# A change to a kernel

A Trainium2 kernel in raw Bass. Each change is traced through the code before it is run; then its result is given, and at the end why.

## The inputs

From the reference program:

~~~python
D_MODEL = 1024
BATCH = 1
SEQ = 256
DEPTH = 1
HEAD_DIM = 64
DSA_GROUPS = ((128, 1), (512, 4), (2048, 16))
DSA_HEADS_PER_GROUP = 4
DSA_HEADS = DSA_HEADS_PER_GROUP * len(DSA_GROUPS)
MOBA_HEADS = 8
MOBA_BLOCK = 256
MOBA_TOPK = 3
MOBA_Q_CHUNK = 64
D_FF = ((8 * D_MODEL // 3 + 127) // 128) * 128
DSA_WIDTH = DSA_HEADS * HEAD_DIM
MOBA_WIDTH = MOBA_HEADS * HEAD_DIM
DSA_OUT = DSA_HEADS_PER_GROUP * HEAD_DIM
IN_WIDTH = 3 * DSA_WIDTH + 3 * MOBA_WIDTH + 2 * D_MODEL
EPS = 1e-6
NEG = -1e30
f32 = jnp.float32
DEPTH_2 = 2
N_Q_A = 16
N_KV_A = 2
GROUP_A = N_Q_A // N_KV_A
WINDOW = 128
BLOCK = 128
N_H_B = 16
ROT_DIM = HEAD_DIM // 4
ROPE_THETA = 500000.0
D_FF_2 = -(-8 * D_MODEL // (3 * 256)) * 256
N_MIXERS = 2
N_A = (DEPTH_2 + 1) // 2
N_B = DEPTH_2 // 2
QKV_A = (N_Q_A + 2 * N_KV_A) * HEAD_DIM
QKV_B = 3 * N_H_B * HEAD_DIM
_drawn_inputs = setup_inputs
def setup_inputs(seed=0):
    out = dict(first_inputs(seed))
    for name, value in second_inputs(seed + 1).items():
        if name != "x":
            out[name + "_2"] = value
    return out
def setup_inputs(seed=0):
    import zlib
    import numpy as np
    out = dict(_drawn_inputs(seed))
    spreads = {}
    factors = {'norm_ffn1': 5.695,
     'norm_mix': 6.612,
     'norm_ffn2': 7.26,
     'norm_final': 2.768,
     'ada_b_2': 3.764,
     'norm1_g_2': 4.204,
     'q_norm_a_2': 8.0,
     'k_norm_a_2': 8.0,
     'sinks_a_2': 32.297,
     'norm2_g_2': 6.08}
    for name, (base, spread) in spreads.items():
        noise = np.random.default_rng([zlib.crc32(name.encode()), seed]).standard_normal(out[name].shape)
        drawn = base * np.exp(spread * noise) if base else spread * noise
        out[name] = __import__('jax').numpy.asarray(drawn.astype(out[name].dtype))
    for name, factor in factors.items():
        out[name] = (out[name] * factor).astype(out[name].dtype)
    return out
~~~

## The kernel

This version passes the check below. Parts that the changes do not touch are left out, as marked.

~~~python
from contextlib import ExitStack
import numpy as np
import concourse.bass as bass
from concourse import mybir
P = 128
S = 256
D = 1024
KD = D // P
FF = 2816
KF = FF // P
HD = 64
EPS = 1e-6
CH = 8
CW = CH * P
RAW = 6
RING = 7
HS = S + 64
FAR = 1e33
NEG = -1e30
ALU = mybir.AluOpType
ACT = mybir.ActivationFunctionType
F32 = mybir.dt.float32
F32R = mybir.dt.float32r
EXP_LN_SET = 6
# ... lines 25 to 31 stand in the diff
HEADS_A = 12
HEADS_B = 8
SLOPE_A = [2.0 ** (-8.0 * (h + 1) / HEADS_A) for h in range(HEADS_A)]
SLOPE_B = [2.0 ** (-8.0 * (h + 1) / HEADS_B) for h in range(HEADS_B)]
def by_output(outs, K, group, late):
    head, rest = outs[:group], outs[group:]
    order = [(o, k) for o in head for k in range(K - late)]
    order += [(o, k) for k in range(K - late, K) for o in head]
    return order + [(o, k) for o in rest for k in range(K)]
def in_groups(outs, *groups):
    order, a = [], 0
    for n in groups:
        order += [(o, k) for k in range(KD) for o in outs[a:a + n]]
        a += n
    return order + [(o, k) for o in outs[a:] for k in range(KD)]
def ffn_order(n):
    outs = [(f"{w}{n}", f) for f in range(KF) for w in ("gate", "up")]
    return in_groups(outs, 4, 4, 4) if n > 1 else in_groups(outs, 4)
def down_order(n):
    return by_output([(f"down{n}", m) for m in range(KD)], KF, 4, 2)
MIX1_OUTS = ([("ka", i) for i in range(6)] + [("va", i) for i in (0, 2, 4)] + [("qa", i) for i in (0, 2, 4, 1, 3, 5)]
             + [("kb", 0), ("vb", 0), ("qb", 0), ("kb", 1), ("qb", 1), ("kb", 2), ("vb", 2), ("qb", 2), ("kb", 3), ("qb", 3)]
             + [(w, i) for i in range(KD) for w in ("ga", "gb")])
def mix1_order():
    order = by_output(MIX1_OUTS[:6], KD, 3, KD)
    for w, i in MIX1_OUTS[6:]:
        pair = (0, 1) if w[0] == "v" else (0,)
        order += [((w, i + n), k) for k in range(KD) for n in pair]
    return order
def up_order():
    return [o for m in range(KD) for o in by_output([("upa", m)], 2, 0, 0) + by_output([("upb", m)], 4, 0, 0)]
MIX2_OUTS = [("k2", 0), ("v2", 0)] + [("q2", i) for i in range(KD)]
MIX3_OUTS = [(w, i) for i in range(KD) for w in ("k3", "v3", "q3")]
def heads_order(name):
    groups = (0, 1, 2, 3), (4, 5), (6, 7)
    order = [((name, m), k) for ks in (range(0, 3), range(3, LATE)) for group in groups for k in ks for m in group]
    return order + [((name, m), k) for m in range(KD) for k in range(LATE, KD)]
STAGES = (("ffn0", ffn_order(0)), ("down0", down_order(0)), ("mix1", mix1_order()), ("up", up_order()),
          ("wout", by_output([("wout", m) for m in range(KD)], KD, 4, KD)),
          ("ffn1", ffn_order(1)), ("down1", down_order(1)), ("mix2", in_groups(MIX2_OUTS, 3)), ("wo2", heads_order("wo2")),
          ("ffn2", ffn_order(2)), ("down2", down_order(2)), ("mix3", in_groups(MIX3_OUTS, 3)), ("wo3", heads_order("wo3")),
# ... lines 73 to 79 stand in the diff
    assert _n % CH == 0
    _n += len(_order)
LAST = {o: i for i, (o, k) in enumerate(TILES)}
FIRST = {o: i for i, (o, k) in reversed(list(enumerate(TILES)))}
PAIRED = ("va", "vb")
MARKS, END, CHUNK_END = set(), {}, []
for _o, _i in LAST.items():
    MARKS.add(_i + 1 if _o[0] in PAIRED and _o[1] % 2 == 0 else _i)
MARKS |= set(range(CH - 1, len(TILES), CH))
_rank = {i: n + 1 for n, i in enumerate(sorted(MARKS))}
for _o, _i in LAST.items():
    END[_o] = _rank[_i + 1 if _o[0] in PAIRED and _o[1] % 2 == 0 else _i]
CHUNK_END = [_rank[c * CH + CH - 1] for c in range(NW)]
NA = 2 * 6 * KD
def stream_order():
    seq, n = [], 0
    for c in range(NW):
        seq.append(("w", c))
        due = sum(share * min(max(c - a, 0), b - a) / (b - a) for a, b, share in ADA_SPANS)
        while n < min(NA, int(due + 1e-6)):
            seq.append(("a", n))
            n += 1
    assert n == NA
    return seq
SEQ = stream_order()
AT = {x: s for s, x in enumerate(SEQ)}
VEC = {}
for _name, _n in (("g_ffn1", 8), ("g_mix", 8), ("g_ffn2", 8), ("g_fin", 8), ("n1", 16), ("n2", 16), ("adab", 96),
                  ("gq", 1), ("gqp", 1), ("gk", 1), ("gkp", 1), ("sink", 16)):
# ... lines 109 to 142 left out
def part_count(c):
    return c + 1 + HALVED
# ... lines 145 to 150 left out
SQUARES = [2 if s == 3 else 1 for s in range(7)]
def square_no(s, m, i):
    return KD * sum(SQUARES[:s]) + m * SQUARES[s] + i + 1
def sum_no(s, m, i):
    return (KD - 1) * sum(SQUARES[:s]) + (m - 1) * SQUARES[s] + i + 1
PARTED = (0, 1, 2, 5)
def part_no(s):
    return sum(i in PARTED for i in range(s + 1))
NORMED = (4, 6)
RAW_F = 4
COLS_F, COLS_AT = 3, 48
def row_no(s, m, anew=False):
    return KD * sum(2 if i in NORMED else 1 for i in range(s)) + (KD if anew else 0) + m + 1
def anew_no(s, m):
    return KD * sum(i in NORMED for i in range(s)) + m + 1
SCALED1 = {o: n + 1 for n, o in enumerate(o for o in MIX1_OUTS if o[0] not in PAIRED)}
VALUED1 = {o: n + 1 for n, o in enumerate(o for o in MIX1_OUTS if o[0] in PAIRED)}
BASE1 = {"qa": 0, "ka": 0, "va": 0, "qb": 6, "kb": 6, "vb": 6}
UNITS = [(jp, g) for jp in range(2) for g in range(3)] + [(None, p) for p in range(4)]
SCORED = (15, 16, 18, 22, 23, 24, 30, 32, 34, 36)
TURNED = (21, 22, 23, 27, 28, 29, 32, 34, 36, 38)
VALUES = (22, 23, 24, 28, 29, 30, 34, 36, 38, 40)
BIASES = 3
BIAS_OF = [((3, SLOPE_B[2 * g + hh]) if jp is None else (g, SLOPE_A[4 * g + 2 * jp + hh])) for jp, g in UNITS for hh in range(2)]
DOWN_AT = {11: (0, 1, 2, 3), 14: (4,), 17: (5,), 20: (6,)}
WOUT_AT = {4: (0, 1, 2, 3), 5: (4,), 6: (5,), 7: (6,)}
WO2_AT = {7: (0, 1)}
MERGE_AT = {1: (0,), 2: (1,), 3: (2, 3), 4: (4,), 5: (5,)}
FFN_OFF = (0, 2, 2, 2)
SCALE_AT = [{**{t: (t // 2 - 1,) for t in range(10, 44, 2)}, **first}
            for first in ({6: (0,), 7: (1,), 8: (2,), 9: (3,)}, {5: (0, 1), 6: (2,), 8: (3,)}, {4: (0, 1), 8: (2,), 9: (3,), 10: (), 12: (4,), 13: (5,)})]
FFN_S = (0, 2, 4, 6)
SUM_AT = (53, 16, 20, 12, 22, 15, 23)
NUDGED = {7: -4, 217: -4, 315: -4}
assert all(c % RING == (RING - 1 if o > 0 else 0) and -16 <= o <= 16 for c, o in NUDGED.items())
ROWS_AT = {4: (6, 8), 6: (6, 8)}
LATE_AT = 17056
RES = ("down0", "wout", "down1", "wo2", "down2", "wo3", "down3")
def two_blocks(nc: bass.Bass, x_in, stream, ada, con_in, c_in, pos_in, out):
    with ExitStack() as ctx:
        def sb(name, shape, dt=F32, scope=ctx):
            return scope.enter_context(nc.sbuf_tensor(name, shape, dt))
        def sem(name):
            return ctx.enter_context(nc.semaphore(name))
        raw = sb("raw", [P, RAW, CW])
        whi = sb("whi", [P, RING * CW + 32], F32R)
        sb("gap_w", [P, 32])
        wlo = sb("wlo", [P, RING * CW + 32], F32R)
        sb("gap_v", [P, 32])
        vx = sb("vx", [P, NVEC + KD * S])
        vec = vx[:, 0:NVEC]
        x = vx[:, NVEC:].rearrange("p (m t) -> p m t", m=KD)
        sb("gap_h", [P, 8])
        hhi = sb("hhi", [P, KD, HS], F32R)
        hlo = sb("hlo", [P, KD, HS], F32R)
        con = sb("con", [P, NCON])
        cond = sb("cond", [P, D])
        mod = sb("mod", [P, 2, 6 * KD])
        gmod = sb("gmod", [P, 2, 2, KD])
        gfin = sb("gfin", [P, KD])
        shift = sb("shift", [P, 2, 2, KD, 2])
        onesr = sb("onesr", [P, P], F32R)
        Rb = sb("Rb", [P, S])
        R1 = sb("R1", [P, S])
# ... lines 215 to 220 left out
        ps = ctx.enter_context(nc.psum_tensor("ps", [P, 8, 512], F32))
# ... lines 222 to 281 left out
        first_in = [sem(f"first_in{i}") for i in range(2 * HALVED)]
        x_part = [sem(f"x_part{i}") for i in range(len(X_PARTS) - 1)]
        cond_in, pos_in_sem, con_all, stored = (sem(n) for n in ("cond_in", "pos_in", "con_all", "stored"))
        hi_done, lo_done, gemm, ada_done = (sem(n) for n in ("hi_done", "lo_done", "gemm", "ada_done"))
# ... lines 286 to 304 left out
        def ring(w, c, a=0, b=CW):
            o = c % RING * CW + 16 + NUDGED.get(c, 0)
            return w[:, o + a:o + b]
# ... lines 308 to 338 left out
            return (((5, 0, 1, 2) if r == 3 else (0, 1, 2, 3))[m // 2], m % 2 * S)
        def gu_pair(n, f):
            return 2 * ((FFN_OFF[n] + f) % 4)
        def scaled_no(n, f):
            return (n * KF if n < 2 else 2 * KF + RAW_F * (n - 2)) + f + 1
        def rs_area(s):
            if s == 0:
                return ps[:, 0, S:2 * S]
            return ps[:, 2 * ((FFN_OFF[s // 2] + 3) % 4) + 1 if s % 2 == 0 else 7, :]
        def mix1_bank(o):
            n = MIX1_OUTS.index(o)
            return n if n < 6 else (n - 6) % 3
        def mix2_bank(o):
            return (0, 1, 5, 3, 4, 6, 0, 1, 5, 0)[MIX2_OUTS.index(o)]
        def mix3_bank(o):
            n = MIX3_OUTS.index(o)
            return (5, 6)[n - 3] if n in (3, 4) else n % 3
        def tokens(tt):
            return slice(P * tt, P + 2 * P * tt)
        block = ctx.enter_context(nc.Block())
        @block.sync
        def _(e):
            def load_x(i):
                a, b = (NVEC + X_PARTS[i] * S if i else 0), NVEC + X_PARTS[i + 1] * S
                e.dma_start(vx[:, a:b], x_in[:, a:b]).then_inc(x_part[i], 16)
            load_x(0)
            for s, (kind, n) in enumerate(SEQ):
                slot = s % RAW
                if s < HALVED:
# ... lines 368 to 375 stand in the diff
                        if kind0 == "w":
                            e.wait_ge(lo_done, part_count(n0))
# ... lines 378 to 385 stand in the diff
                    e.dma_start(con[:], con_in).then_inc(con_all, 16)
                    e.dma_start(pos[:], pos_in).then_inc(pos_in_sem, 16)
            for m in range(KD):
                e.wait_ge(x_new, 6 * KD + m + 1)
                e.dma_start(out[m * P:(m + 1) * P, :], x[:, m, :]).then_inc(stored, 16)
            e.wait_ge(stored, 16 * KD)
        def landed(e, s):
            slot = s % RAW
            e.wait_ge(raw_in[slot], 16 * (s // RAW + (slot >= HALVED)))
        @block.tensor
        def _(e):
            at = [0]
            def tiles(upto, begin, operand):
                while at[0] < upto:
                    i = at[0]
                    o, kt = TILES[i]
                    c, j = divmod(i, CH)
                    bank = begin(o, i == FIRST[o])
                    r_hi, r_lo = operand(o, kt)
                    if j == 0:
                        e.wait_ge(hi_done, part_count(c))
                    if o[0] in PAIRED:
                        wh, wl = (ring(w, c, j * P, (j + 2) * P) for w in (whi, wlo))
                        for tt in range(2):
                            b, x_hi, x_lo = bank[:, tt * S:tt * S + S], r_hi[:, tt * P:tt * P + P], r_lo[:, tt * P:tt * P + P]
                            e.matmul(b, x_hi, wh, start=kt == 0 and tt == 0, stop=False, skip_group_check=True)
                            if j == 0 and tt == 0:
                                e.wait_ge(lo_done, part_count(c))
                            e.matmul(b, x_hi, wl, start=False, stop=False, skip_group_check=True)
                            mm = e.matmul(b, x_lo, wh, start=False, stop=kt == KD - 1, skip_group_check=True)
                        at[0] = i + 2
                    else:
                        wh, wl = (ring(w, c, j * P, (j + 1) * P) for w in (whi, wlo))
                        shared = o[0] in ("wo2", "wo3") and o[1] % 2 == 1
                        e.matmul(bank, wh, r_hi, start=i == FIRST[o] and not shared, stop=False, skip_group_check=True)
                        e.matmul(bank, wh, r_lo, start=False, stop=False, skip_group_check=True)
                        if j == 0:
                            e.wait_ge(lo_done, part_count(c))
                        mm = e.matmul(bank, wl, r_hi, start=False, stop=i == LAST[o], skip_group_check=True)
                        at[0] = i + 1
                    if at[0] - 1 in MARKS:
                        mm.then_inc(gemm, 1)
            def normed(s, n, anew=False):
                seen = set()
                def operand(o, kt):
# ... lines 431 to 436 left out
                    return hhi[:, kt, 0:n], hlo[:, kt, 0:n]
                return operand
            def sums(s):
                n, bank = SQUARES[s], rs_area(s)
                if s in PARTED:
                    if s == 0:
                        e.wait_ge(onesr_ok, 1)
                    e.wait_ge(sr_hi, part_no(s))
                    e.matmul(bank[:, 0:S], onesr[:], sr[:, 0, :], start=True, stop=False, skip_group_check=True)
                    e.wait_ge(sr_lo, part_no(s))
                    e.matmul(bank[:, 0:S], onesr[:], sr[:, 1, :], start=False, stop=True, skip_group_check=True).then_inc(rs_sum, 1)
                else:
                    e.wait_ge(ss_done, sum_no(s, KD - 1, n - 1))
                    for i in range(n):
                        mm = e.matmul(bank[:, i * S:(i + 1) * S], k("ones"), ss[i][:], start=True, stop=True, skip_group_check=True)
                    mm.then_inc(rs_sum, 1)
            def root_columns():
                e.wait_ge(rb_done, 2)
                for tt in range(2):
                    mm = e.matmul(ps[:, 7, tt:tt + 1], Rb[:, tt * P:(tt + 1) * P], k("ident", 0, 1), start=True, stop=True, skip_group_check=True)
                mm.then_inc(rt_sum, 1)
                e.wait_ge(rt_sum, 1)
            def first_chunks():
                outs = [o for o, kt in TILES[:4]]
                for kt in range(2 * HALVED):
                    e.wait_ge(h_hi, row_no(0, kt))
                    e.wait_ge(h_lo, row_no(0, kt))
                    e.wait_ge(hi_done, kt + 1)
                    banks = [ps[:, gu_pair(0, f) + (w[0] == "u"), 0:S] for w, f in outs]
                    c, j = divmod(4 * kt, CH)
                    for i, bank in enumerate(banks):
                        wh = ring(whi, c, (j + i) * P, (j + i + 1) * P)
                        e.matmul(bank, wh, hhi[:, kt, 0:S], start=kt == 0, stop=False, skip_group_check=True)
# ... lines 470 to 478 stand in the diff
                def begin(o, new):
                    w, f = o
                    up = w[0] == "u"
                    if new:
                        if f >= 4 and not up:
                            if n < 2 or f < RAW_F + 4:
                                e.wait_ge(gu_scaled, scaled_no(n, f - 4))
                            else:
                                e.wait_ge(hid_f, n * KF + f - 3)
                        if f == 3 and up and n:
                            e.wait_ge(rb_done, s + 1)
                        if n == 2 and f == 0 and up:
                            e.wait_ge(x_new, (s - 1) * KD + 2)
                    return ps[:, gu_pair(n, f) + up, 0:S + 2 if f < RAW_F and n > 1 or f == COLS_F and n == 0 else S]
                operand = normed(s, S + 2 if n > 1 else S)
                if n == 0:
                    first_chunks()
                    tiles(COLS_AT, begin, operand)
                    e.wait_ge(cols_ok, 1)
                    rows = operand
                    def operand(o, kt):
                        rows(o, kt)
                        return (hhi[:, kt, 0:S + 2], hlo[:, kt, 0:S + 2]) if o[1] == COLS_F else rows(o, kt)
                tiles(c0 + SUM_AT[s], begin, operand)
                sums(s)
                if n > 1:
                    tiles(c0 + 8 * CH, begin, operand)
                    operand = normed(s, S, True)
                tiles(c0 + 44 * CH, begin, operand)
            def down(n):
                c0 = C0[f"down{n}"] * CH
# ... lines 510 to 525 left out
                tiles(c0 + 22 * CH, begin, operand)
            def turn(dst, src, n):
                for j in range(n):
                    mm = e.transpose(dst[:, j * P:(j + 1) * P], src(j), k("ident"))
                return mm
            def times_values(pT, value, first, last):
                bank = ps[:, 7, :]
                for tt, cols in enumerate((slice(0, S), slice(P, S))):
                    for hh in range(2):
                        mm = e.matmul(bank[HD * hh:HD * hh + HD, cols], value(tt, hh), pT(hh)[:, S * tt:S + P * tt],
                                      start=first and tt == 0, stop=last and tt == 1, skip_group_check=True)
                return mm
            def mix1():
                c0 = C0["mix1"] * CH
                operand = normed(1, S)
                def begin(o, new):
# ... lines 542 to 550 left out
                    bank = mix1_bank(MIX1_OUTS[n])
                    return ps[:, bank, :] if o[0] in PAIRED else ps[:, bank, 0:S]
                def upto(tick, tile=0):
                    tiles(c0 + tick * CH + tile, begin, operand)
                def scores(u):
# ... lines 556 to 560 left out
                    for part in range(2):
                        for hh in range(2):
                            half = slice(HD * hh, HD * hh + HD)
                            mm = e.matmul(ps[:, 3 + hh, P * part:P + 2 * P * part], q1[half, i, P * part:P * part + P], k1[half, i, 0:P + P * part],
                                          start=True, stop=True, skip_group_check=True)
                    mm.then_inc(s1_done, 1)
                def keys_first(u):
# ... lines 568 to 571 left out
                    for hh in range(2):
                        for j in range(3):
                            mm = e.transpose(ps[:, 6 - hh, j * P:(j + 1) * P], sA[:, hh, g % 2 if jp is None else g, j * P:(j + 1) * P], k("ident"))
                    mm.then_inc(t1_done, 1)
# ... lines 576 to 584 left out
                upto(0, SUM_AT[1])
# ... lines 586 to 597 left out
            def up():
# ... lines 599 to 612 left out
                tiles((C0["up"] + 6) * CH, begin, operand)
            def wout():
# ... lines 615 to 626 left out
                tiles((C0["wout"] + 8) * CH, begin, operand)
# ... lines 628 to 642 left out
            def mix2():
                c0 = C0["mix2"] * CH
# ... lines 645 to 660 left out
                def upto(tick, tile=0):
                    tiles(c0 + min(tick * CH + tile, 10 * CH), begin, operand)
                    if tick >= 10:
                        tiles(c0 + tick * CH + tile, *products)
                def turn_queries(n, w1, w2):
# ... lines 666 to 670 left out
                    bank = ps[:, 2, :]
                    e.matmul(bank[:, 0:S], k("perm"), w1, start=True, stop=True, skip_group_check=True)
                    for tt in range(2):
                        mm = e.matmul(bank[:, S + 2 * tt:S + 2 * tt + 2], w2[:, tt * P:(tt + 1) * P], k("blk"), start=True, stop=True,
                                      skip_group_check=True)
                    mm.then_inc(x2_done, 1)
                def key_roots():
                    e.wait_ge(dgk_ok, 1)
                    e.wait_ge(du2, 2)
                    for hh in range(2):
                        mm = e.matmul(ps[HD * hh:HD * hh + HD, 2, 0:S], k("ones", 0, HD), dgk[:, hh, :], start=True, stop=True,
                                      skip_group_check=True)
                    mm.then_inc(kb2_done, 1)
                def scores(i):
# ... lines 685 to 690 left out
                    for part in range(2):
                        for hh in range(2):
                            half = slice(HD * hh, HD * hh + HD)
                            mm = e.matmul(ps[:, 3 + hh, P * part:P + 2 * P * part], q2[half, i, P * part:P * part + P], kT2[half, 0:P + P * part],
                                          start=True, stop=True, skip_group_check=True)
                    mm.then_inc(s2_done, 1)
                def keys_first(i):
# ... lines 698 to 704 left out
                    for j in range(6):
                        dst = ps[:, 6, j * P:(j + 1) * P] if j < 4 else ps[:, 7, (j - 2) * P:(j - 1) * P]
                        o = (1, 2 + P, 2 + 2 * P)[j % 3]
                        mm = e.transpose(dst, s2[:, i % 4, j // 3, o:o + P], k("ident"))
                    mm.then_inc(t2_done, 1)
# ... lines 710 to 716 left out
                upto(0, SUM_AT[3])
# ... lines 718 to 741 left out
            def mix3():
                c0 = C0["mix3"] * CH
# ... lines 744 to 758 left out
                def upto(tick, tile=0):
                    tiles(c0 + min(tick * CH + tile, 24 * CH), begin, operand)
                    if tick >= 24:
                        tiles(c0 + tick * CH + tile, *products)
                def turn_values(i):
# ... lines 764 to 767 left out
                    for j in range(2):
                        mm = e.transpose(ps[:, 3 + j, 3 * P:4 * P], vt3[:, i % 2, 1, j * P:(j + 1) * P], k("ident"))
                    mm.then_inc(vT3_done, 1)
                def scores(i):
# ... lines 772 to 775 left out
                    for part in range(2):
                        for hh in range(2):
                            half = slice(HD * hh, HD * hh + HD)
                            mm = e.matmul(ps[:, 3 + hh, S * part:S + P * part], k3[half, b, 1, P * part:P * part + P], q3[half, b, 1, P * part:S],
                                          start=True, stop=True, skip_group_check=True)
                    mm.then_inc(z3_done, 1)
                def behind(i):
                    for hh in range(2):
# ... lines 784 to 790 left out
                        for part in range(2):
                            e.matmul(c[:, 0:3 * P], trir[:, 0, :], zr3[:, n, part, :], start=part == 0, stop=False, skip_group_check=True)
                        for part in range(2):
                            mm = e.matmul(c[:, P:S], trir[:, 1, :], zr3[:, n, part, S:3 * P], start=False, stop=part == 1, skip_group_check=True)
                        mm.then_inc(c3_done, 1)
# ... lines 796 to 802 left out
                upto(0, SUM_AT[5])
# ... lines 804 to 819 left out
            for _ in range(WARM):
                mm = e.matmul(ps[:, 7, 0:S], Rb[:, 0:P], Rb[:], start=True, stop=True, skip_group_check=True)
            mm.then_inc(warmed, 1)
# ... lines 823 to 836 left out
        def _(e):
            at = [HALVED]
            def lo(upto):
                while at[0] < len(SEQ) and (SEQ[at[0]][0] == "a" or SEQ[at[0]][1] <= upto):
                    s = at[0]
                    kind, n = SEQ[s]
                    slot = s % RAW
                    at[0] += 1
                    if kind == "w":
                        e.wait_ge(hi_done, part_count(n))
                        e.tensor_tensor(ring(wlo, n), raw[:, slot, :], ring(whi, n).bitcast(F32), ALU.subtract).then_inc(lo_done, 1)
                    else:
                        layer, j = divmod(n, 6 * KD)
                        landed(e, s)
                        if n == 0:
                            e.wait_ge(cond_ok, 1)
                        e.tensor_tensor_reduce(raw[:, slot, :], raw[:, slot, :], cond[:], 1.0, v("adab", n), ALU.mult, ALU.add,
                                               mod[:, layer, j:j + 1]).then_inc(ada_done, 1)
            def first_lo(i):
                c, w = i // 2, CW // 2
                a = slice(i % 2 * w, (i % 2 + 1) * w)
                e.wait_ge(hi_done, i + 1)
                e.tensor_tensor(ring(wlo, c)[:, a], raw[:, c, a], ring(whi, c)[:, a].bitcast(F32), ALU.subtract).then_inc(lo_done, 1)
            def operand_lo(s, m):
                e.wait_ge(h_hi, row_no(s, m))
                e.scalar_tensor_tensor(hlo[:, m, 0:S], x[:, m, :], gain(s, m), hhi[:, m, 0:S].bitcast(F32), ALU.mult, ALU.subtract).then_inc(h_lo, 1)
# ... lines 863 to 866 left out
            def row_lo(s, m):
                e.wait_ge(h_hi, row_no(s, m, True))
                e.scalar_tensor_tensor(hlo[:, m, 0:S], tb[:, m % 3, :], shift_of(s, m), hhi[:, m, 0:S].bitcast(F32), ALU.add,
# ... lines 870 to 878 left out
            def residual(r, m):
                b, o = res_bank(r, m)
                e.wait_ge(gemm, END[(RES[r], m | 1 if r in (3, 5) else m)])
# ... lines 882 to 884 left out
            def residuals(r, ms, c):
                for m in ms:
                    residual(r, m)
                lo(c)
# ... lines 889 to 894 left out
            def variance(s):
                bank = rs_area(s)
                e.wait_ge(rs_sum, s + 1)
                var = e.tensor_scalar(R2[:], bank[:, 0:S], 1.0 / D, EPS, ALU.mult, ALU.add)
                if SQUARES[s] == 2:
                    v_step.mark(var)
                    e.wait_ge(v_step.sem, v_step.n)
                    var = e.scalar_tensor_tensor(tb[:, 2, :], R2[:], EPS * D, bank[:, S:2 * S], ALU.mult, ALU.add)
# ... lines 903 to 942 left out
            def shift_lo(j):
                layer, half = divmod(j, 2)
                e.wait_ge(sh_hi, j + 1)
                e.tensor_tensor(hlo[:, :, S:S + 2], shift[:, layer, half, :, :], hhi[:, :, S:S + 2].bitcast(F32), ALU.subtract).then_inc(sh_lo, 1)
            def scale_gu(n, f):
                p, b = gu_pair(n, f), f % 3
                if n > 1 and f >= RAW_F:
                    return
                e.wait_ge(gemm, END[(f"up{n}", f)])
                if f == 0:
                    e.wait_ge(rb_done, FFN_S[n] + 1)
                if f >= 3:
                    e.wait_ge(hid_lo, n * KF + f - 2)
                if n > 1:
                    e.tensor_copy(bcol[:, b, :], ps[:, p:p + 2, S])
                e.tensor_tensor(gu[:, b, :, :], ps[:, p:p + 2, 0:S], Rb[:].unsqueeze(1).to_broadcast([P, 2, S]), ALU.mult).then_inc(gu_scaled, 1)
            def hidden(n, f):
                b = f % 3
                e.wait_ge(sg_done, n * KF + f + 1)
                if n > 1 and f >= RAW_F:
                    e.wait_ge(hid_lo, n * KF + f - 2)
                    h = e.tensor_tensor(hidf[:, b, :], ps[:, gu_pair(n, f) + 1, 0:S], sg[:, b, :], ALU.mult)
                elif n > 1:
                    h = e.scalar_tensor_tensor(hidf[:, b, :], gu[:, b, 1, :], bcol[:, b, 1:2], sg[:, b, :], ALU.add, ALU.mult)
                else:
                    h = e.tensor_tensor(hidf[:, b, :], gu[:, b, 1, :], sg[:, b, :], ALU.mult)
                h.then_inc(hid_f, 1)
            def hidden_lo(n, f):
                e.wait_ge(hid_hi, n * KF + f + 1)
# ... lines 972 to 989 stand in the diff
                    for f in scale_at.get(t - 1, ()):
                        hidden_lo(n, f)
                    if n == 0 and t == 30:
                        rope_angles()
                    if n == 0 and t == 32:
                        rope_tables()
            def down(n):
                c0 = C0[f"down{n}"]
                r = RES.index(f"down{n}")
                for t in range(22):
                    if t == 0:
                        scale_gu(n, 21)
                        lo(c0 + 3)
                        hidden(n, 21)
                    if t == 1:
                        lo(c0 + 4)
                        hidden_lo(n, 21)
                    if t == 2 and 0 < n < 4 and r < 6:
                        modulate(r - 2)
                    if t in DOWN_AT:
                        residuals(r, DOWN_AT[t], c0 + t + 3)
                    lo(c0 + t + 3)
                    if t == 3 and 0 < n < 4 and r < 6:
                        shift_lo(r - 2)
                residuals(r, (7,), c0 + 25)
            def rope_angles():
                pi = float(np.pi)
                c1 = 6.28125
# ... lines 1018 to 1043 left out
            def mix1():
                c0 = C0["mix1"]
                def scaled(o):
                    w, i = o
                    e.wait_ge(gemm, END[o])
# ... lines 1049 to 1102 left out
                for t in range(46):
# ... lines 1104 to 1112 left out
                    lo(c0 + t + 3)
# ... lines 1114 to 1129 left out
            def up():
                c0 = C0["up"]
                def merged(m):
                    i = m % 2
                    bank = (4, 6, 2, 0)[m % 4]
                    e.wait_ge(gemm, END[("upb", m)])
# ... lines 1136 to 1139 left out
                    e.tensor_tensor(mg[:, i, 0, :], ps[:, bank, 0:S], gr[:, 0, m, :], ALU.mult)
                    v_step.mark(e.tensor_tensor(mg[:, i, 1, :], ps[:, bank + 1, 0:S], gr[:, 1, m, :], ALU.mult))
# ... lines 1142 to 1146 left out
                for t in range(6):
                    for m in MERGE_AT.get(t, ()):
                        merged(m)
                    lo(c0 + t + 3)
# ... lines 1151 to 1156 left out
                lo(c0 + 9)
            def wout():
                c0 = C0["wout"]
                for t in range(1, 8):
                    if t in WOUT_AT:
                        residuals(1, WOUT_AT[t], c0 + t + 3)
                    lo(c0 + t + 3)
                residuals(1, (7,), c0 + 11)
            def mix2():
                c0 = C0["mix2"]
                e.tensor_scalar(nsink[:], v("sink", 0, 16), -1.0, None, ALU.mult).then_inc(nsink_ok, 1)
                def plain(o, dst, bias):
                    e.wait_ge(gemm, END[o])
                    if o == ("k2", 0):
                        e.wait_ge(rb_done, 4)
                    bank = ps[:, mix2_bank(o), :]
                    e.tensor_copy(bias, bank[:, S:S + 1])
                    e.tensor_tensor(dst, bank[:, 0:S], Rb[:], ALU.mult).then_inc(plain2, 1)
                def partner(n, w, sin, st):
                    bank = ps[:, 2, :]
# ... lines 1177 to 1179 left out
                    e.tensor_tensor(w, bank[:, 0:S], rope[:, sin, :], ALU.mult)
                    e.tensor_scalar(st[:, 20:24], bank[:, S:S + 4], 1.0 / HD, EPS, ALU.mult, ALU.add).then_inc(du2, 1)
# ... lines 1182 to 1218 left out
                for t in range(1, 18):
# ... lines 1220 to 1244 left out
                    lo(c0 + t + 3)
# ... lines 1246 to 1258 left out
                lo(c0 + 21)
            def mix3():
                c0 = C0["mix3"]
                def plain(o):
# ... lines 1263 to 1265 left out
                    e.wait_ge(gemm, END[o])
# ... lines 1267 to 1273 left out
                    bank = ps[:, mix3_bank(o), :]
                    e.tensor_scalar(st3[:, b, j:j + 1], bank[:, S:S + 1], HD ** -0.5 if w[0] == "q" else 1.0, None, ALU.mult)
                    e.tensor_tensor((k3, q3, vt3)[j][:, b, 0, :], bank[:, 0:S], Rb[:], ALU.mult).then_inc(plain3, 1)
# ... lines 1277 to 1301 left out
                for t in range(1, 32):
# ... lines 1303 to 1315 left out
                    lo(c0 + t + 3)
# ... lines 1317 to 1320 left out
                        if i > 2:
                            heads_lo(i - 3)
                        if i > 1:
                            logs(i - 2)
                    if phase == 2 and 0 < i < KD:
                        low_part(i - 1)
                    if t == 26:
                        low_part(KD - 1)
                    if t == 27:
                        heads_lo(KD - 2)
                        logs(KD - 1)
                    if t == 29:
                        heads_lo(KD - 1)
                    if t == 25:
                        modulate(3)
                    if t == 27:
                        shift_lo(3)
                for ms in ((2, 3), (4, 5), (6, 7)):
                    residuals(5, ms, c0 + 34)
                lo(c0 + 35)
            e.memset(Rb[:], 0.0).then_inc(zeroed, 1)
            e.wait_ge(zeroed, 1)
            nothing = Rb[:, 0:2 * KD].rearrange("p (m t) -> p m t", m=KD)
            e.tensor_copy(hhi[:, :, S:S + 2], nothing)
            e.tensor_copy(hlo[:, :, S:S + 2], nothing).then_inc(cols_ok, 1)
            v_step.mark(e.memset(R1[:, 0:P], 1.0))
            e.wait_ge(v_step.sem, v_step.n)
            e.tensor_copy(onesr[:], R1[:, 0:P]).then_inc(onesr_ok, 1)
            v_step.mark(e.memset(shift[:], 0.0))
# ... lines 1350 to 1357 stand in the diff
            up()
            wout()
            ffn(1)
            down(1)
            mix2()
            ffn(2)
            down(2)
            mix3()
            ffn(3)
            down(3)
        @block.scalar
        def _(e):
            at = [HALVED]
            def hi(upto):
                while at[0] < len(SEQ) and (SEQ[at[0]][0] == "a" or SEQ[at[0]][1] <= upto):
                    s = at[0]
                    kind, n = SEQ[s]
                    at[0] += 1
                    if kind == "w":
                        landed(e, s)
                        if n >= RING:
                            e.wait_ge(gemm, CHUNK_END[n - RING])
                        e.activation(ring(whi, n), raw[:, s % RAW, :], ACT.Copy).then_inc(hi_done, 1)
            def first_hi(i):
                c, w = i // 2, CW // 2
                a = slice(i % 2 * w, (i % 2 + 1) * w)
                e.wait_ge(first_in[i], 16)
                e.activation(ring(whi, c)[:, a], raw[:, c, a], ACT.Copy).then_inc(hi_done, 1)
            def exp_ln_table():
                e.add_instruction(mybir.InstLoadActFuncSet(name=nc.get_next_instruction_name(), act_func_set_id=EXP_LN_SET))
            def operand_hi(s, m):
                if s == 0:
                    e.wait_ge(x_part[X_PART_OF[m]], 16)
                else:
                    e.wait_ge(x_new, (s - 1) * KD + m + 1)
                e.activation(hhi[:, m, 0:S], x[:, m, :], ACT.Copy, scale=gain(s, m)).then_inc(h_hi, 1)
            def rows_hi(s, c, per, part):
                for m in range(part * KD // 2, (part + 1) * KD // 2):
                    e.wait_ge(t_done, anew_no(s, m))
                    e.wait_ge(gemm, CHUNK_END[c + ((m + 1) * per - 1) // KD])
                    e.activation(hhi[:, m, 0:S], tb[:, m % 3, :], ACT.Identity, bias=shift_of(s, m)).then_inc(h_hi, 1)
# ... lines 1399 to 1404 left out
            def operands(s, ms):
                for m in ms:
                    operand_hi(s, m)
# ... lines 1408 to 1424 left out
            def shift_hi(j):
                layer, half = divmod(j, 2)
                e.wait_ge(mod_ok, j + 1)
                e.wait_ge(gemm, END[(f"up{(j + 1) // 2 + 1}", 21)] if j != 1 and j != 3 else END[(("q2", 7), ("q3", 7))[j // 2]])
                e.activation(hhi[:, :, S:S + 2], shift[:, layer, half, :, :], ACT.Copy).then_inc(sh_hi, 1)
            def gated(n, f):
                b = f % 3
                if n > 1 and f >= RAW_F:
                    e.wait_ge(gemm, END[(f"up{n}", f)])
# ... lines 1434 to 1441 left out
            def ffn(n):
                s, c0 = FFN_S[n], C0[f"ffn{n}"]
                at_root = 2 if n else 5
                scale_at = SCALE_AT[min(n, 2)]
                for t in range(44):
                    if t == at_root:
# ... lines 1448 to 1452 left out
                    hi(c0 + t + 4)
# ... lines 1454 to 1467 left out
            def down(n):
                c0 = C0[f"down{n}"]
                r = RES.index(f"down{n}")
                for t in range(22):
                    if t == 0:
                        gated(n, 21)
                    hi(c0 + t + 4) if t not in DOWN_AT else None
# ... lines 1475 to 1480 left out
                    if t in DOWN_AT:
                        if r < 6:
                            operands(r + 1, DOWN_AT[t])
                        hi(c0 + t + 4)
                if r < 6:
                    operands(r + 1, (7,))
                    hi(c0 + 26)
            def mix1():
                c0 = C0["mix1"]
                def values(i, o):
                    e.wait_ge(gemm, END[o])
                    if i == 0:
                        e.wait_ge(rt_done, 1)
                    bank = ps[:, mix1_bank(o), :]
                    for tt in range(2):
                        t = e.activation(v1[:, tt, i * P:(i + 2) * P], bank[:, tt * S:tt * S + S], ACT.Copy, scale=rtok[:, tt:tt + 1])
# ... lines 1497 to 1518 left out
                for t in range(46):
# ... lines 1520 to 1527 left out
                    hi(c0 + t + 4)
# ... lines 1529 to 1548 left out
            def up():
# ... lines 1550 to 1553 left out
                for t in range(6):
# ... lines 1555 to 1561 left out
                    hi(c0 + t + 4)
                merged_hi(6)
                merged_hi(7)
                hi(c0 + 10)
                exp_ln_table()
            def wout():
                c0 = C0["wout"]
                for t in range(1, 8):
                    if t in WOUT_AT:
                        operands(2, WOUT_AT[t])
                    hi(c0 + t + 4)
                operands(2, (7,))
                hi(c0 + 12)
            def mix2():
# ... lines 1576 to 1604 left out
                for t in range(1, 18):
# ... lines 1606 to 1623 left out
                    hi(c0 + t + 4)
# ... lines 1625 to 1636 left out
                hi(c0 + 22)
            def mix3():
# ... lines 1639 to 1675 left out
                for t in range(1, 32):
# ... lines 1677 to 1680 left out
                        for w in ("k3", "v3", "q3"):
                            shifted(w, 0)
                    elif t > 3 and i < KD:
                        shifted(("k3", "v3", "q3")[phase], i)
                    if phase == 2 and 0 < i < KD:
                        high_part(i - 1)
                    if t == 26:
                        high_part(KD - 1)
                    hi(c0 + t + 4)
                    if t == 1:
                        sums_hi(5)
                    if phase == 0 and 0 < i <= KD:
                        if i > 2:
                            heads_hi(i - 3)
                        values(i - 1)
                        log_terms(i - 1)
                        if i > 1:
                            exps(i - 2)
                    if t == 27:
                        heads_hi(KD - 2)
                        exps(KD - 1)
                    if t == 29:
                        heads_hi(KD - 1)
                    if t == 26:
                        shift_hi(3)
                    if t - 24 in WO2_AT:
                        operands(6, WO2_AT[t - 24])
                for ms in ((2, 3), (4, 5), (6, 7)):
# ... lines 1709 to 1720 stand in the diff
            down(0)
            mix1()
            up()
            wout()
            ffn(1)
            down(1)
            mix2()
            ffn(2)
            down(2)
            mix3()
            ffn(3)
            down(3)
        @block.gpsimd
        def _(e):
            def sums(s, ms):
                for m in ms:
                    for i in range(SQUARES[s]):
                        e.wait_ge(sq_done, square_no(s, m, i))
                        if m > 1:
                            e.wait_ge(ss_done, sum_no(s, m - 1, i))
                        e.tensor_tensor(ss[i][:], sq[i][:, m % 2, :], ss[i][:], ALU.add).then_inc(ss_done, 1)
            def biases():
                e.wait_ge(con_all, 16)
                e.wait_ge(gemm, END[("down0", 7)])
                for j, (g, slope) in enumerate(BIAS_OF):
                    if j >= BIASES:
                        e.wait_ge(low1, 2 * (j - BIASES) + 2)
                    e.tensor_scalar(bias1[:, j % BIASES, :], k("dist", g * S, S), -slope, None, ALU.mult).then_inc(bias1_ok, 1)
# ... lines 1749 to 1792 left out
def layout(inputs):
# ... lines 1794 to 1808 left out
    stream = np.empty((NW, P, CH, P), np.float32)
    for i, ((name, m), kt) in enumerate(TILES):
        stream[i // CH, :, i % CH, :] = w[name][kt * P:(kt + 1) * P, m * P:(m + 1) * P]
# ... lines 1812 to 1843 left out
~~~

## The check

Each version is built for the chip and then run in the instruction-level simulator with its race detector on. The run must end, and the outputs must be finite and agree with the reference within bounds. A version can fail by a data race, a semaphore race, a deadlock, NaN or inf, wrong values, a read of memory that it has not written, or a refusal by the build. The simulator fills memory that was never written with NaN and refuses most reads of bytes that still belong to an earlier tile.

## Change 1, to the kernel above

~~~diff
--- before.py
+++ after.py
@@ -25,7 +25,7 @@
 WARM = 4
 LATE = 6
 TURNS = 3
-HALVED = 3
+HALVED = 4
 ADA_SPANS = ((20, 66, 30), (126, 190, 42), (226, 274, 24))
 X_PARTS = (0, 1, 2, 3, 4, 6, 8)
 X_PART_OF = (0, 1, 2, 3, 4, 4, 5, 5)
@@ -73,7 +73,7 @@
           ("ffn3", ffn_order(3)), ("down3", down_order(3)))
 TILES = [t for _, order in STAGES for t in order]
 NW = len(TILES) // CH
-assert len(TILES) % CH == 0
+assert len(TILES) % CH == 0 and 2 * HALVED == KD
 C0, _n = {}, 0
 for _name, _order in STAGES:
     C0[_name] = _n // CH
@@ -368,8 +368,8 @@
                     w = CW // 2
                     for i in range(2):
                         e.dma_start(raw[:, s, i * w:(i + 1) * w], stream[s][:, i * w:(i + 1) * w]).then_inc(first_in[2 * s + i], 16)
-                        if 2 * s + i < 4:
-                            load_x(2 * s + i + 1)
+                        if 2 * s + i < 4 or 2 * s + i == 5:
+                            load_x(min(2 * s + i + 1, 5))
                 else:
                     if s >= RAW:
                         kind0, n0 = SEQ[s - RAW]
@@ -378,8 +378,6 @@
                         else:
                             e.wait_ge(ada_done, n0 + 1)
                     e.dma_start(raw[:, slot, :], (stream if kind == "w" else ada)[n]).then_inc(raw_in[slot], 16)
-                if s == HALVED - 1:
-                    load_x(5)
                 if s == 16:
                     e.dma_start(cond[:], c_in).then_inc(cond_in, 16)
                 if s == 24:
@@ -470,9 +468,9 @@
                         e.matmul(bank, wh, hlo[:, kt, 0:S], start=False, stop=False, skip_group_check=True)
                     e.wait_ge(lo_done, kt + 1)
                     for i, bank in enumerate(banks):
-                        mm = e.matmul(bank, ring(wlo, c, (j + i) * P, (j + i + 1) * P), hhi[:, kt, 0:S], start=False, stop=False, skip_group_check=True)
-                    if kt % 2:
-                        mm.then_inc(gemm, 1)
+                        mm = e.matmul(bank, ring(wlo, c, (j + i) * P, (j + i + 1) * P), hhi[:, kt, 0:S], start=False, stop=kt == KD - 1, skip_group_check=True)
+                        if 4 * kt + i in MARKS:
+                            mm.then_inc(gemm, 1)
                 at[0] = HALVED * CH
             def ffn(n):
                 s, c0 = FFN_S[n], C0[f"ffn{n}"] * CH
@@ -972,18 +970,20 @@
                 e.tensor_tensor(hidlo[:, f, :], hidf[:, f % 3, :], hidhi[:, f, :].bitcast(F32), ALU.subtract).then_inc(hid_lo, 1)
             def ffn(n):
                 s, c0 = FFN_S[n], C0[f"ffn{n}"]
-                at_root = 2 if n else 6
+                at_root = 2 if n else 5
                 scale_at = SCALE_AT[min(n, 2)]
                 for t in range(44):
                     if t == at_root:
                         variance(s)
+                        if n == 0:
+                            lo(c0 + t + 3)
                         inverse(s)
                     if n > 1 and t in ROWS_AT[s]:
                         rows_anew(s, ROWS_AT[s].index(t))
                     for f in scale_at.get(t, ()):
                         scale_gu(n, f)
                     lo(c0 + t + 3)
-                    if n < 2 and t == (0 if n else 3):
+                    if n < 2 and t == (0 if n else 4):
                         sums_lo(s)
                     for f in scale_at.get(t, ()):
                         hidden(n, f)
@@ -1350,8 +1350,7 @@
             e.wait_ge(x_part[0], 16)
             for m in range(KD):
                 operand_lo(0, m)
-                if m < 2 * HALVED:
-                    first_lo(m)
+                first_lo(m)
             ffn(0)
             down(0)
             mix1()
@@ -1709,12 +1708,9 @@
                     operands(6, ms)
                 hi(c0 + 36)
             exp_ln_table()
-            for m in range(2 * HALVED):
+            for m in range(KD):
                 operand_hi(0, m)
                 first_hi(m)
-            operand_hi(0, 6)
-            operand_hi(0, 7)
-            hi(3)
             for m in range(3):
                 squares(0, m)
             ffn(0)
~~~

### Trace

1. Hunks in order.
- `HALVED = 4`: alters `first_in` (6 to 8 semaphores), `part_count`, `landed`, `at = [HALVED]` on two engines, and the first_chunks range.
- Assert adds `2 * HALVED == KD`.
- Sync: part 5 of x moves inside the half loop; the old `if s == HALVED - 1` block goes.
- first_chunks: `stop` at the last kt, and a `gemm` increment per marked tile.
- Vector ffn: `at_root` 6 to 5, an `lo` between `variance` and `inverse`, `sums_lo` from t=3 to t=4 for n=0.
- Vector prologue: `first_lo` for all eight m.
- Scalar prologue: eight pairs of operand_hi/first_hi; `hi(3)` goes.

2. Constants. KD = 1024/128 = 8 and 2*4 = 8, so the assert holds. `ffn_order(0)` is `in_groups(outs, 4)`: tiles 0 to 31 are k=0..7 over gate0, up0, gate1, up1, so tile number is 4k+i. Chunk c holds k = 2c and 2c+1. Four halved chunks are therefore exactly the first group, and a half chunk (512 columns) is one k. `first_hi(i)` with c = i//2 covers chunks 0..3, inside RAW=6 slots and RING=7.

3. Sync issue. s=0..3, half index 0..7. Index 0..3 loads parts 1..4 (`min` leaves 1, 2, 3, 4). Index 5 gives min(6,5)=5; index 4, 6, 7 load none. Part 0 precedes the loop. Each of `x_part[0..5]` gets one 16, as X_PARTS with seven entries wants. Part 5 follows both halves of s=2, the same place as before. Nothing in these four trips waits, so no cycle starts here.

4. Are raw slots still counted right? `landed` waits 16 * (s//RAW + (slot >= HALVED)). s=4, slot 4: 16, its first `raw_in`. s=6, slot 0: 16*(1+0), first through `raw_in[0]`. s=9, slot 3: 16, and slot 3's s=3 load went to `first_in`, so 16 is right. s=10, slot 4: 32, second. The rule agrees. Each count has one DMA in flight per slot, since from s=6 on s waits `lo_done` (or `ada_done`) of s-6 first. Allocation of `raw_in` is in lines left out.

5. `part_count(c) = c + 1 + HALVED`. After eight halves `hi_done` and `lo_done` are 8; chunk 4 makes 9 = 4+1+4. Sync at s=6 waits `lo_done` ≥ 5 for chunk 0, more than its two halves; s=7: 6, s=8: 7, s=9: 8. All of these come from the vector prologue, which needs only s<4 loads and x parts. s=10 waits 9, chunk 4, which needs s=4, already issued. No circle. That slot write is also after the scalar's read, since lo waits hi.

6. Does `gemm` keep its ranks? LAST is 28 (gate0), 29 (up0), 30 (gate1), 31 (up1). MARKS below 32: 7, 15, 23, 28, 29, 30, 31. In first_chunks, kt=1, i=3 is 7; kt=3, i=3 is 15; kt=5, i=3 is 23; kt=7 gives 28 to 31. kt=0, 2, 4, 6 end at 3, 11, 19, 27: none marked. Total seven, CHUNK_END[3] = _rank[31] = 7. The old `if kt % 2` would have given only four, so the per-tile test is what makes this right. The increment at tile 28 rides the third and last product for gate0, after its hi products in program order; the Trainium skill's TensorE page says matmuls complete in program order. up0's END = 5, so `scale_gu(0, 0)` reads banks 0 and 1 after the last products of gate0 and up0; PE's later `sums(0)` in bank 0 is ordered before that read by vector's wait on `rs_sum` in variance at t=5.

7. Are accumulation starts intact? `start=kt == 0` only on the first product of each of banks 0..3, one group per bank. `stop=kt == KD - 1` on the last. Afterward at[0] = 32, and `tiles` begins gate2 with `FIRST`, bank 4. The four f<2 groups no longer pass through `tiles`, so none restarts. `sums(0)` at tile 53 starts in bank 0, columns S..2S; its `start` clears bits, not data, and gate0 is finished by then, so nothing is lost.

8. Operands of first_chunks at kt=6 and 7. It waits `h_hi` and `h_lo` ≥ 7, 8, plus `hi_done`, `lo_done` ≥ 7, 8. Scalar's loop gives operand_hi(m) then first_hi(m) for m=0..7, vector operand_lo(m) then first_lo(m). Each first_lo(i) waits hi_done i+1, matching the order. Columns 0:S only, so the extra hhi columns are not read before `cols_ok`. `tiles(COLS_AT)` from 32 to 48 remains before that wait.

9. Removed `hi(3)`: scalar `at` starts at SEQ[4], chunk 4. No 'a' entry stands before chunk 20, so SEQ[s] = ("w", s) here. ffn t=0 calls `hi(4)`; vector t=0 calls `lo(3)`, which does nothing as 4 > 3; t=1 does lo(4). Chunk 3 is written once on each side.

10. Now the moved waits on vector for ffn(0). t=1..4 do lo(4)..lo(7); then sums_lo(0) at t=4; t=5: variance, lo(8), inverse; t=6: scale_gu(0,0). lo(7) needs hi(7) at scalar t=3, which waits `gemm` 1 and the load of s=7 (lo_done 6): both from the prologue. So placing sums_lo after lo(7) waits on nothing that depends on sr.

11. variance waits `rs_sum` 1. PE issues sums(0) after tile 53, in chunk 6 (48..55), needing hi(6) and lo(6): scalar t=2, vector t=3, both earlier. It also needs sr_hi, sr_lo and `onesr_ok`: sr_lo comes at vector t=4, before variance. Gate3 has no begin wait at n=0. The scalar position of sums_hi(0) is left out; the scalar's `hi` waits up to t=4 need only gemm 1 and 2 and loads through s=8, so none of these hangs on variance.

12. Could lo(8) between variance and inverse lock? It waits hi_done 13, from scalar `hi(8)` at t=4, printed `hi(c0 + t + 4)`. Scalar's `at_root` for n=0 is 5, and its root block stands before `hi(9)`. So hi(8) (gemm 2, load s=8 after lo_done 7) precedes the scalar's wait on variance. Vector then reaches inverse while scalar does the root. The inner lines of both are left out; the order across engines holds. With the old vector root at 6, lo(8) also came before inverse, so the vector order of lo(8) against inverse is unchanged.

13. Does lo(8) touch what inverse uses? It reads raw slot 2 and whi ring slot 1, writes wlo ring slot 1 and increments `lo_done`. variance uses R2 and bank 0 at S:2S; `SQUARES[0]` is 1, so tb is untouched. lo marks no v_step. wlo slot 1 held chunk 1: hi(8) waited CHUNK_END[1] = 2, and lo follows hi, so PE's reads are past.

14. After the root. t=6 scale_gu(0,0) waits END[up0] and rb_done 1, given at t=5. PE's gate4 at tile 64 waits `gu_scaled` 1; that needs nothing of chunk 8 on PE. scalar hi(15), at t=11, waits CHUNK_END[8], after t=6. Still moving. lo(9) at t=6 needs hi(9) from scalar t=5, after the root which variance fed. Rb: warm products read it before rs_sum in PE order, so writing it a tick sooner is still behind them.

15. Weighing. No count disagrees, no bank is restarted under a live group, and no wait turns back on itself. The riskiest new access is PE's chunk 3 at kt=6,7 with its marks at tiles 28 to 31; `if 4 * kt + i in MARKS` together with the `hi_done`/`lo_done` waits at kt+1 closes it. The remaining doubt is in unseen uses of HALVED and in the scalar's sums_hi place. The forecast is a pass.

Verdict before the run: it passes the check (chance of passing: 93 in 100).

### Result

The version passed the check. It also gave the right result on a Trainium2 chip.

## Why change 1 passed

A near version deadlocked:

~~~text
DeadlockException: Deadlock detected!
simulate(): machine quiescent with 33 timeline(s) still parked — deadlock:
  core 0 I-12466: parked on SemWait { wait: SyncWait { sync_type: semaphore, id: 126, ant_name: Some("gemm"), wait_mode: sem_ge_imm, wait_value: Some(75), wait_reg: None }, receive_overhead_ns: 7 }
  core 0 I-15093: parked on SemWait { wait: SyncWait { sync_type: semaphore, id: 130, ant_name: Some("x_new"), wait_mode: sem_ge_imm, wait_value: Some(8), wait_reg: None }, receive_overhead_ns: 8 }
[cut]
~~~

From that version to this one:

~~~diff
--- before.py
+++ after.py
@@ -181,5 +181,5 @@
             for first in ({6: (0,), 7: (1,), 8: (2,), 9: (3,)}, {5: (0, 1), 6: (2,), 8: (3,)}, {4: (0, 1), 8: (2,), 9: (3,), 10: (), 12: (4,), 13: (5,)})]
 FFN_S = (0, 2, 4, 6)
-SUM_AT = (54, 16, 20, 12, 22, 15, 23)
+SUM_AT = (53, 16, 20, 12, 22, 15, 23)
 NUDGED = {7: -4, 217: -4, 315: -4}
 assert all(c % RING == (RING - 1 if o > 0 else 0) and -16 <= o <= 16 for c, o in NUDGED.items())
@@ -469,7 +469,7 @@
                     e.wait_ge(lo_done, kt + 1)
                     for i, bank in enumerate(banks):
-                        mm = e.matmul(bank, ring(wlo, c, (j + i) * P, (j + i + 1) * P), hhi[:, kt, 0:S], start=False, stop=False, skip_group_check=True)
-                    if kt % 2:
-                        mm.then_inc(gemm, 1)
+                        mm = e.matmul(bank, ring(wlo, c, (j + i) * P, (j + i + 1) * P), hhi[:, kt, 0:S], start=False, stop=kt == KD - 1, skip_group_check=True)
+                        if 4 * kt + i in MARKS:
+                            mm.then_inc(gemm, 1)
                 at[0] = HALVED * CH
             def ffn(n):
~~~

The easiest break was the `gemm` count. With `HALVED = 4`, `first_chunks` issues tiles 0 to 31, where MARKS holds 7, 15, 23, 28, 29, 30, 31: chunk ends plus the LAST tiles of gate0, up0, gate1 and up1. Seven increments are owed. `if 4 * kt + i in MARKS:` pays all seven. The rule comes from the code: every rank in END and CHUNK_END counts one increment per marked tile.

The near version's `if kt % 2:` paid four. From there `gemm` stays three short. Recounting: ffn0 has 44 chunk ends plus 28, 29 and 30, so 47. down0 has 22 chunk ends plus three lasts inside chunks (tiles 109, 131 and 153 of its order), since 84, 85 and 86 are lasts too, three more: 28. `END[("down0", 7)]` is therefore 75, the value parked on in the message, while down0 ends with the count at 72. The first tiles of mix1 go k by k over three outputs, so without the k=7 operand, which needs the last residual, they can pay at most two more marks (tiles 7 and 15 of that stage): 74, still below 75. The second parked wait, `x_new` 8, is likely `operand_hi(1, 7)`, waiting for that last residual. Earlier waits passed because PE ran ahead.

The diff also sets `stop` on the last products and moves `SUM_AT` from 54 to 53; neither enters this count, and no separate run isolates them.

The trace in hindsight. The forecast was right. Step 6 decided it: seven marks, CHUNK_END[3] = 7, and "The old `if kt % 2` would have given only four", the very shortage the near run shows. One slip is harmless: step 11 puts sums(0) after tile 53, but `tiles` stops before its `upto`, so it follows tile 52, still in chunk 6. Steps 11 and 12 lean on left-out lines (the scalar's sums_hi place, the inner lines of the root), and step 4 on the allocation of `raw_in`; all said so. The pass settles, for the simulator, the doubt in step 15 about unseen uses of HALVED and the sums_hi position. The correct chip run is a separate observation.

To carry over. When a special-cased loop takes over more tiles of a stream, recount the increments it owes against the table that ranks the waits, including tiles that become the last of their output inside the new range.
